# A change to a kernel

A Trainium2 kernel in raw Bass. Each change is traced through the code before it is run; then its result is given, and at the end why.

## The inputs

From the reference program:

~~~python
D_MODEL = 1024
BATCH = 1
SEQ = 2048
DEPTH = 1
N_MIXERS = 4
BLOCK = 128
EPS = 1e-6
SB_HEADS = 16
SB_HEAD_DIM = D_MODEL // SB_HEADS
SB_WIDTH = SB_HEADS * SB_HEAD_DIM
GM_WIDTH = 2 * D_MODEL
GM_CHUNK = 128
GM_GROUPS = 16
CV_WIDTH = 2 * D_MODEL
CV_KERNEL = 31
FX_HEADS = 16
FX_HEAD_DIM = D_MODEL // FX_HEADS
FX_WIDTH = FX_HEADS * FX_HEAD_DIM
kernel_name = "hybrid_sb_gmlp_conv_fox_trunk"
_drawn_inputs = setup_inputs
def setup_inputs(seed: int = 0) -> dict:
    key = jax.random.key(seed)
    ks = iter(jax.random.split(key, 32))
    nA, nB, nC, nD = _layer_counts()
    f32 = jnp.float32
    def nrm(shape, scale):
        return jax.random.normal(next(ks), shape, f32) * scale
    def gain(n, width):
        return 1.0 + nrm((n, width), 0.02)
    d_in = D_MODEL ** -0.5
    return {
        "x": nrm((BATCH, SEQ, D_MODEL), 1.0),
        "a_norm": gain(nA, D_MODEL),
        "a_w_in": nrm((nA, D_MODEL, 4 * SB_WIDTH), d_in),
        "a_w_out": nrm((nA, SB_WIDTH, D_MODEL), SB_WIDTH ** -0.5),
        "b_norm": gain(nB, D_MODEL),
        "b_w_in": nrm((nB, D_MODEL, 3 * GM_WIDTH), d_in),
        "b_v_ln_g": gain(nB, GM_WIDTH),
        "b_v_ln_b": nrm((nB, GM_WIDTH), 0.02),
        "b_w_s": nrm((nB, GM_GROUPS, GM_CHUNK, GM_CHUNK), GM_CHUNK ** -0.5),
        "b_b_s": 1.0 + nrm((nB, GM_GROUPS, GM_CHUNK), 0.1),
        "b_w_out": nrm((nB, GM_WIDTH, D_MODEL), GM_WIDTH ** -0.5),
        "c_norm": gain(nC, D_MODEL),
        "c_w_in": nrm((nC, D_MODEL, 3 * CV_WIDTH), d_in),
        "c_conv_w": nrm((nC, CV_KERNEL, CV_WIDTH), CV_KERNEL ** -0.5),
        "c_conv_b": nrm((nC, CV_WIDTH), 0.02),
        "c_ln_g": gain(nC, CV_WIDTH),
        "c_ln_b": nrm((nC, CV_WIDTH), 0.02),
        "c_w_out": nrm((nC, CV_WIDTH, D_MODEL), CV_WIDTH ** -0.5),
        "d_norm": gain(nD, D_MODEL),
        "d_w_in": nrm((nD, D_MODEL, 4 * FX_WIDTH + FX_HEADS), d_in),
        "d_b_f": 3.0 + nrm((nD, FX_HEADS), 0.5),
        "d_w_out": nrm((nD, FX_WIDTH, D_MODEL), FX_WIDTH ** -0.5),
        "final_norm": 1.0 + nrm((D_MODEL,), 0.02),
    }
def setup_inputs(seed=0):
    import zlib
    import numpy as np
    out = dict(_drawn_inputs(seed))
    spreads = {}
    factors = {'a_norm': 4.658, 'final_norm': 2.825}
    for name, (base, spread) in spreads.items():
        noise = np.random.default_rng([zlib.crc32(name.encode()), seed]).standard_normal(out[name].shape)
        drawn = base * np.exp(spread * noise) if base else spread * noise
        out[name] = __import__('jax').numpy.asarray(drawn.astype(out[name].dtype))
    for name, factor in factors.items():
        out[name] = (out[name] * factor).astype(out[name].dtype)
    return out
~~~

## The kernel

This version passes the check below. Parts that the changes do not touch are left out, as marked.

~~~python
import concourse.bass as bass
from concourse import mybir
from contextlib import ExitStack
F32 = mybir.dt.float32
F32R = mybir.dt.float32r
BF16 = mybir.dt.bfloat16
ALU = mybir.AluOpType
ACT = mybir.ActivationFunctionType
P = 128
S = 2048
D = 1024
H = 16
DH = D // H
KT = D // P
NB = S // P
CH = 512
NC = S // CH
CB = CH // P
EPS = 1e-6
Z_SCALE = DH ** -0.5
def as_f32(ap):
    return ap.bitcast(F32)
def pass_waits(eng, passed):
    eng.sem_inc(passed, 1)
def rms_chain(nc, dve, chain, count, mean_sq, root, recip, tmp):
    def link(ins):
        nonlocal count
        ins.then_inc(chain, 1)
        count = count + 1
        dve.wait_ge(chain, count)
    link(nc.vector.reciprocal(recip, root))
    link(nc.vector.tensor_tensor(tmp, recip, recip, ALU.mult))
    link(nc.vector.tensor_tensor(tmp, tmp, mean_sq, ALU.mult))
    link(nc.vector.tensor_scalar(tmp, tmp, -0.5, 1.5, ALU.mult, ALU.add))
# ... lines 35 to 41 stand in the diff
        def pb(name):
# ... lines 43 to 49 stand in the diff
        norm_row = sb("a_norm_row", [P, D], F32)
        junk = sb("square_junk", [P, D], BF16)
        stg_hi = [sb(f"stage_hi{p}", [P, KT, P], F32R) for p in range(2)]
        stg_lo = [sb(f"stage_lo{p}", [P, KT, P], F32R) for p in range(2)]
        vst = sb("v_stage", [P, 2, CH], F32)
        stat = sb("stat", [P, 2, 5], F32)
        zeros = sb("zeros", [D // CH, CH], F32)
        tp = [[pb(f"hT_ps{p}{q}") for q in range(2)] for p in range(2)]
        vp = [pb(f"v_ps{p}") for p in range(2)]
        s_ident = sem("ident_ready")
# ... lines 60 to 65 stand in the diff
        s_mean = sem("mean_square_ready")
        s_root = sem("root_ready")
        s_chain = sem("rms_chain")
# ... lines 69 to 71 left out
        s_lo = sem("stage_lo_ready")
        s_keep_hi = sem("hT_hi_kept")
        s_keep_lo = sem("hT_lo_kept")
        s_v = sem("v_ready")
        s_vst = sem("v_evacuated")
        s_vout = [sem(f"v_stored{p}") for p in range(2)]
        s_stage = sem("stage_reloaded")
        s_passed = sem("waits_passed_norm")
        s_zero = sem("zero_row")
# ... lines 81 to 106 stand in the diff
                for p in range(2):
                    sp.wait_ge(s_vout[p], 16 * NB)
            @block.gpsimd
            def _(pool):
                nc.gpsimd.memset(ident[:], 0.0).then_inc(s_ident, 1)
# ... lines 112 to 133 stand in the diff
                    act.wait_ge(s_x[p], 8 * (s - p) + 16)
                    if not first:
                        act.wait_ge(s_sumsq, s)
                    nc.scalar.activation(junk[:], xt[:, p, :], ACT.Square,
# ... lines 138 to 141 left out
                def stage_hi(s, p, first):
                    act.wait_ge(s_tr, s + 1)
                    if not first:
                        act.wait_ge(s_v, s - 1)
                        act.wait_ge(s_keep_hi, s - 1)
                    for q in range(2):
                        nc.scalar.activation(stg_hi[p][:, 4 * q:4 * q + 4, :].rearrange("p k t -> p (k t)"),
                                             tp[p][q][:], ACT.Copy).then_inc(s_hi, 1)
                def evacuate(s, p, first):
                    act.wait_ge(s_v, s + 1)
                    if not first:
                        act.wait_ge(s_vout[p], 8 * (s - p))
                    nc.scalar.activation(vst[:, p, :], vp[p][:], ACT.Copy).then_inc(s_vst, 1)
                def store(s, p, rows, half):
# ... lines 156 to 171 stand in the diff
                evacuate(0, 0, True)
                store(0, 0, slice(0, P), 0)
                squares(3, 1)
                root(3, 1)
                stage_hi(2, 0, False)
                evacuate(1, 1, True)
                store(1, 1, slice(P, 2 * P), 0)
                with act.Fori(1, NB // 2 - 1) as i:
                    squares(2 * i + 2, 0)
                    root(2 * i + 2, 0)
                    stage_hi(2 * i + 1, 1, False)
                    evacuate(2 * i, 0, False)
                    store(2 * i, 0, bass.ts(2 * i, P), 0)
                    squares(2 * i + 3, 1)
                    root(2 * i + 3, 1)
                    stage_hi(2 * i + 2, 0, False)
# ... lines 188 to 198 stand in the diff
                        store(NB + 2 * i + p, p, bass.ts(2 * i + p, P), 1)
            @block.vector
            def _(dve):
                def mean(s, p):
                    dve.wait_ge(s_sumsq, s + 1)
                    nc.vector.tensor_scalar(stat[:, p, 1:2], stat[:, p, 0:1], 1.0 / D, EPS, ALU.mult, ALU.add).then_inc(s_mean, 1)
                def normed(s, p):
                    dve.wait_ge(s_root, s + 1)
                    rms_chain(nc, dve, s_chain, CHAIN * s, stat[:, p, 1:2], stat[:, p, 2:3], stat[:, p, 3:4], stat[:, p, 4:5])
                    nc.vector.scalar_tensor_tensor(xt[:, p, :], xt[:, p, :], stat[:, p, 3:4], norm_row[:],
                                                   ALU.mult, ALU.mult).then_inc(s_h, 1)
                def stage_lo(s, p, first):
                    if not first:
                        dve.wait_ge(s_keep_lo, s - 1)
                    for q in range(2):
                        dve.wait_ge(s_hi, 2 * s + q + 1)
                        nc.vector.tensor_tensor(stg_lo[p][:, 4 * q:4 * q + 4, :].rearrange("p k t -> p (k t)"), tp[p][q][:],
                                                as_f32(stg_hi[p][:, 4 * q:4 * q + 4, :].rearrange("p k t -> p (k t)")),
# ... lines 217 to 230 stand in the diff
                keep_hi(1, 1, slice(P, 2 * P))
                with dve.Fori(1, NB // 2 - 1) as i:
                    mean(2 * i + 1, 1)
                    normed(2 * i + 1, 1)
                    stage_lo(2 * i, 0, False)
                    keep_hi(2 * i, 0, bass.ts(2 * i, P))
                    mean(2 * i + 2, 0)
                    normed(2 * i + 2, 0)
                    stage_lo(2 * i + 1, 1, False)
                    keep_hi(2 * i + 1, 1, bass.ts(2 * i + 1, P))
                mean(NB - 1, 1)
                normed(NB - 1, 1)
# ... lines 243 to 255 stand in the diff
                    pe.wait_ge(s_h, s + 1)
                    for k in range(KT):
# ... lines 258 to 277 stand in the diff
                    transposes(2 * i + 1, 1)
                    project(2 * i, 0, False, s_lo, 4 * i + 2)
                    transposes(2 * i + 2, 0)
# ... lines 281 to 298 stand in the diff
        out_lo = [sb(f"out_lo{p}", [P, NC, CH], F32) for p in range(2)]
        va = sb("v_here", [P, D], F32)
# ... lines 301 to 307 stand in the diff
        s_ohi = sem("out_hi_ready")
        s_olo = sem("out_lo_ready")
        s_out = [sem(f"tile_stored{p}") for p in range(2)]
        s_passed = sem("waits_passed_qkg")
# ... lines 312 to 315 left out
        s_dout = sem("dv_stored")
        NT = 3 * KT
        NQK = 2 * KT
# ... lines 319 to 326 stand in the diff
                sp.dma_start(va[:], v_dram[0:P, :]).then_inc(s_va, 16)
                sp.dma_start(vb[:], v_dram[1:P + 1, :]).then_inc(s_va, 16)
                def load_dv(t):
                    sp.dma_start(va[:], v_dram[bass.ds(t * P, P), :]).then_inc(s_va, 16)
                    sp.dma_start(vb[:], v_dram[bass.ds(t * P + 1, P), :]).then_inc(s_va, 16)
                def store_dv(t):
                    sp.wait_ge(s_dlo, t + 2)
# ... lines 334 to 341 stand in the diff
                    sp.wait_ge(s_olo, NC * (t + 1))
                    sp.dma_start(qk_hi[rows, :], out_hi[p][:].rearrange("p c n -> p (c n)")).then_inc(s_out[p], 16)
                    sp.dma_start(qk_lo[rows, :], out_lo[p][:].rearrange("p c n -> p (c n)")).then_inc(s_out[p], 16)
                def store_gate(t, p):
# ... lines 346 to 352 stand in the diff
                        load_dv(2 * i + p + 1)
                        store(2 * i + p, p)
                for p in range(2):
                    load(NQK - 2 + p, p)
                    store_dv(NQK - 2 + p)
                    if p == 0:
                        load_dv(NQK - 1)
                    store(NQK - 2 + p, p)
                with sp.Fori(NQK // 2, NT // 2 - 1) as i:
                    for p in range(2):
                        load(2 * i + p, p)
                        store_gate(2 * i + p, p)
                for p in range(2):
                    store_gate(NT - 2 + p, p)
                for p in range(2):
                    sp.wait_ge(s_out[p], 16 * NQK + 8 * (NT - NQK))
# ... lines 369 to 391 stand in the diff
                        cols = slice(c * CH, (c + 1) * CH)
                        for k in range(KT):
                            for n, (a, b) in enumerate(((w_hi, hT_hi), (w_hi, hT_lo), (w_lo, hT_hi))):
                                last = nc.tensor.matmul(pp[p][c][:], a[p][:, k, :], b[:, k, cols],
                                                        start=(k == 0 and n == 0), stop=(k == KT - 1 and n == 2))
                        last.then_inc(s_pp, 1)
                for p in range(2):
                    tile(p, p, True)
                with pe.Fori(1, NT // 2) as i:
# ... lines 401 to 403 left out
            def _(act):
                def dv_hi(t, rows=P):
                    nc.scalar.activation(dv[0:rows, :, 0, :], va[0:rows, :].rearrange("p (h n) -> p h n", h=H),
                                         ACT.Copy).then_inc(s_dhi, 1)
                def tile_hi(t, p, first, func, stores):
                    def out(c):
                        return out_hi[p][:, c, :].bitcast(F32R) if func == ACT.Copy else out_hi[p][:, c, :]
                    if not first:
                        act.wait_ge(s_out[p], stores)
                    for c in range(NC):
                        act.wait_ge(s_pp, NC * t + c + 1)
                        nc.scalar.activation(out(c), pp[p][c][:], func).then_inc(s_ohi, 1)
                def dv_hi_of(t):
# ... lines 417 to 422 stand in the diff
                    dv_hi_of(p)
                    tile_hi(p, p, True, ACT.Copy, None)
                with act.Fori(1, NQK // 2) as i:
                    for p in range(2):
                        dv_hi_of(2 * i + p)
                        tile_hi(2 * i + p, p, False, ACT.Copy, 32 * i)
                with act.Fori(NQK // 2, NT // 2) as i:
                    for p in range(2):
                        tile_hi(2 * i + p, p, False, ACT.Sigmoid, 16 * i + 16 * NQK // 2)
            @block.vector
            def _(dve):
                def dv_lo(t, rows=P):
                    dve.wait_ge(s_dhi, t + 2)
                    nc.vector.tensor_tensor(dv[0:rows, :, 1, :], va[0:rows, :].rearrange("p (h n) -> p h n", h=H),
                                            as_f32(dv[0:rows, :, 0, :]), ALU.subtract).then_inc(s_dlo, 1)
                def dif(t):
                    dve.wait_ge(s_va, 32 * (t + 1) + 16)
                    nc.vector.tensor_tensor(va[:], vb[:], va[:], ALU.subtract).then_inc(s_dif, 1)
                def tile_lo(t, p, op, stores, first):
                    if not first:
                        dve.wait_ge(s_out[p], stores)
# ... lines 444 to 449 stand in the diff
                    dv_lo(p)
                    tile_lo(p, p, ALU.subtract, None, True)
                with dve.Fori(1, NQK // 2) as i:
                    for p in range(2):
                        dif(2 * i + p)
                        dv_lo(2 * i + p)
                        tile_lo(2 * i + p, p, ALU.subtract, 32 * i, False)
                with dve.Fori(NQK // 2, NT // 2) as i:
# ... lines 458 to 461 left out
STEPS = head_steps()
HS = len(STEPS)
PAIR = 2 * HS
LEAD_SCORES = 8
LEAD_SCAN = 6
LEAD_TURN = 3
RU, RZ, RT, RO = 4, 2, 4, 2
def phase_attention(nc, qk_hi, qk_lo, dv_dram, vb_dram, w_out, o_hi, o_lo, wo_hi, wo_lo, ident):
    with ExitStack() as ctx:
        def sb(name, shape, dt):
            return ctx.enter_context(nc.sbuf_tensor(name, shape, dt))
        def pb(name):
            return ctx.enter_context(nc.psum_tensor(name, [P, CH], F32))
        def sem(name):
            return ctx.enter_context(nc.semaphore(name))
        q_t = [sb(f"q_parts{p}", [P, S], F32R) for p in range(2)]
        kh_t = [sb(f"k_hi_twice{p}", [P, S], F32R) for p in range(2)]
        kl_t = [sb(f"k_lo_twice{p}", [P, S], F32R) for p in range(2)]
        dv_t = [sb(f"dv_head{p}", [P, NB, P], F32R) for p in range(2)]
        vb_t = [sb(f"v_first{p}", [NB, P], F32R) for p in range(2)]
        block_of = sb("block_of_token", [NB, S], F32R)
        u_t = [[sb(f"u{n}_{r}", [P, CH], F32) for r in range(CB)] for n in range(RU)]
        rt_hi = [sb(f"r_turned_hi{n}", [P, CH], F32R) for n in range(RT)]
        rt_lo = [sb(f"r_turned_lo{n}", [P, CH], F32R) for n in range(RT)]
        o_st = [sb(f"o_stage{n}", [P, CH], F32) for n in range(RO)]
        wo_raw = sb("w_out_raw", [P, D], F32)
        unbroken = sb("unbroken", [P, CH], F32)
        z_ps = [pb(f"z_ps{n}") for n in range(RZ)]
# ... lines 490 to 495 stand in the diff
        s_u = sem("u_ready")
        s_r = sem("scan_ready")
        s_t = sem("turned")
        s_hi = sem("r_hi_ready")
        s_lo = sem("r_lo_ready")
# ... lines 501 to 503 left out
        s_passed = sem("waits_passed_attention")
# ... lines 505 to 507 left out
        NLOAD = 6 * 16
# ... lines 509 to 514 left out
        with nc.Block() as block:
            @block.sync
            def _(sp):
                def load(h, p):
                    rows = bass.ds(h * DH, DH)
                    krows = bass.ds(h * DH + D, DH)
                    for half in range(2):
                        part = slice(half * DH, (half + 1) * DH)
# ... lines 523 to 532 stand in the diff
                    pass_waits(sp, s_passed)
                    rows = bass.ds((2 * pairs + p) * DH, DH)
                    sp.dma_start(o_hi[rows, c * CH:(c + 1) * CH], o_st[c % RO][0:DH, :]).then_inc(s_oout[c % RO], 16)
                    sp.dma_start(o_lo[rows, c * CH:(c + 1) * CH], o_st[c % RO][DH:P, :]).then_inc(s_oout[c % RO], 16)
                with sp.Fori(0, H // 2 - 1) as i:
                    for p in range(2):
# ... lines 539 to 544 stand in the diff
                    sp.wait_ge(s_oout[n], 32 * H * NC // 2)
            @block.gpsimd
            def _(pool):
                tmp = as_f32(block_of[:])
# ... lines 549 to 551 left out
                nc.gpsimd.affine_select(out=unbroken[:], in_=unbroken[:], compare_op=ALU.is_ge, fill=0.0, base=0,
                                        pattern=[[-1, CH]], channel_multiplier=1).then_inc(s_const, 1)
# ... lines 554 to 558 left out
                for k in range(KT):
# ... lines 560 to 565 left out
                    nc.gpsimd.tensor_tensor(wo_lo[:, k, :], wo_raw[:], as_f32(wo_hi[:, k, :]), ALU.subtract).then_inc(s_wolo, 1)
            def over_pairs(eng, body):
# ... lines 568 to 570 left out
                body((H // 2 - 1) * PAIR, False, True)
            @block.tensor
            def _(pe):
                def scores(at, m):
                    p, (c, j, r) = (m // HS) % 2, STEPS[m % HS]
                    lo = score_cols(m)
                    tau = slice(c * CH + r * P, c * CH + (r + 1) * P)
                    sig = slice(j * CH + lo, (j + 1) * CH)
# ... lines 579 to 587 stand in the diff
                    unit = (m // CB) % RU
                    for t in range(turn_width(m) // P):
                        lo = t * P if j == c else 0
                        last = nc.tensor.transpose(t_ps[m % RT][:, t * P:(t + 1) * P],
                                                   u_t[unit][t][:, r * P - lo:(r + 1) * P - lo], ident[:])
                    last.then_inc(s_t, 1)
                def scans_for(m):
                    c, j, r = STEPS[m % HS]
                    return m + 1 if j == c else m - r + CB
                def weigh(m):
# ... lines 598 to 600 left out
                    if j == c and r == 0:
                        nc.tensor.matmul(out[:], vb_t[p][:], block_of[:, c * CH:(c + 1) * CH], start=True, stop=False)
                    end = j == NC - 1 and r == CB - 1
                    weights = dv_t[p][:, j * CB + r, :]
                    nc.tensor.matmul(out[:, 0:w], weights, rt_hi[m % RT][:, 0:w], start=False, stop=False)
                    last = nc.tensor.matmul(out[:, 0:w], weights, rt_lo[m % RT][:, 0:w], start=False, stop=end)
# ... lines 607 to 614 stand in the diff
                for m in range(LEAD_TURN):
                    pe.wait_ge(s_r, scans_for(m))
                    turn(m)
                def pair(at, first, last):
                    for n in range(PAIR):
# ... lines 620 to 626 stand in the diff
                            turn(n + LEAD_TURN)
                        pe.wait_ge(s_lo, at + n + 1)
                        weigh(n)
                over_pairs(pe, pair)
            @block.scalar
            def _(act):
                def stick(at, m):
                    w = CH - score_cols(m)
                    act.wait_ge(s_z, at + m + 1)
                    nc.scalar.activation(u_t[(m // CB) % RU][STEPS[m % HS][2]][:, 0:w], z_ps[m % RZ][:, 0:w],
                                         ACT.Sigmoid, scale=-Z_SCALE).then_inc(s_u, 1)
                def hi(at, m):
                    w = turn_width(m)
                    act.wait_ge(s_t, at + m + 1)
                    nc.scalar.activation(rt_hi[m % RT][:, 0:w], t_ps[m % RT][:, 0:w], ACT.Copy).then_inc(s_hi, 1)
# ... lines 642 to 644 left out
                def empty(at, g, first):
                    c, pairs = g % NC, at // PAIR
                    act.wait_ge(s_o, NC * 2 * pairs + g + 1)
                    if not (first and g < RO):
                        act.wait_ge(s_oout[c % RO], 32 * (NC * pairs + g // RO))
                    nc.scalar.activation(o_st[c % RO][:], o_ps[c % RO][:], ACT.Copy).then_inc(s_ost, 1)
# ... lines 651 to 666 left out
            def _(dve):
                def scan(at, m):
# ... lines 669 to 671 left out
                    if j != c:
# ... lines 673 to 675 left out
                        dve.wait_ge(s_r, at + m - CB + 1)
                    dve.wait_ge(s_u, at + m + 1)
                    nc.vector.tensor_tensor_scan(u, u, other, start, ALU.mult, op).then_inc(s_r, 1)
                def lo(at, m):
                    w = turn_width(m)
                    dve.wait_ge(s_hi, at + m + 1)
                    nc.vector.tensor_tensor(rt_lo[m % RT][:, 0:w], t_ps[m % RT][:, 0:w],
                                            as_f32(rt_hi[m % RT][:, 0:w]), ALU.subtract).then_inc(s_lo, 1)
# ... lines 684 to 692 left out
def phase_output(nc, x, final_norm, o_hi, o_lo, g_dram, out, wo_hi, wo_lo):
    with ExitStack() as ctx:
        def sb(name, shape, dt):
            return ctx.enter_context(nc.sbuf_tensor(name, shape, dt))
        def sem(name):
            return ctx.enter_context(nc.semaphore(name))
        GB = 2
# ... lines 700 to 706 left out
        xt = sb("x_again", [P, GB, D], F32)
# ... lines 708 to 710 left out
        yp = [[[ctx.enter_context(nc.psum_tensor(f"y_ps{p}{b}{f}", [P, CH], F32)) for f in range(2)]
# ... lines 712 to 714 left out
        s_x = [sem(f"x_again_loaded{b}") for b in range(GB)]
# ... lines 716 to 727 left out
        with nc.Block() as block:
            @block.sync
            def _(sp):
                sp.dma_start(norm_row[:], final_norm.rearrange("(a n) -> a n", a=1).to_broadcast([P, D])).then_inc(s_norm, 16)
                def load(t, p):
                    for tile, src in ((oa, o_hi), (ob, o_lo), (gt, g_dram)):
                        sp.dma_start(tile[:, p, :, :],
                                     src.rearrange("(k p) t -> p k t", p=P)[:, :, bass.ds(t * GT, GT)]).then_inc(s_in[p], 16)
                def load_x(t, b, first):
                    if not first:
                        sp.wait_ge(s_stored[b], 16 * t)
                    sp.dma_start(xt[:, b, :], x[bass.ds(t * GT + b * P, P), :]).then_inc(s_x[b], 16)
# ... lines 740 to 755 left out
            def _(pe):
                def group(t, p, first):
                    pe.wait_ge(s_mlo, t + 1)
                    for b in range(GB):
# ... lines 760 to 762 left out
                        for f in range(2):
                            cols = slice(f * CH, (f + 1) * CH)
                            for k in range(KT):
                                for n, (a, w) in enumerate(((m_hi, wo_hi), (m_hi, wo_lo), (m_lo, wo_hi))):
                                    last = nc.tensor.matmul(yp[p][b][f][:], a[p][:, k, tok], w[:, k, cols],
                                                            start=(k == 0 and n == 0), stop=(k == KT - 1 and n == 2))
                        last.then_inc(s_y, 1)
# ... lines 770 to 775 left out
            def _(dve):
                def gate(t, p, first):
# ... lines 778 to 782 left out
                    nc.vector.tensor_tensor(m_lo[p][:], oa[:, p], as_f32(m_hi[p][:]), ALU.subtract).then_inc(s_mlo, 1)
                def finish(t, p, b):
                    n = GB * t + b
                    dve.wait_ge(s_y, n + 1)
                    dve.wait_ge(s_x[b], 16 * (t + 1))
                    for f in range(2):
                        cols = slice(f * CH, (f + 1) * CH)
                        last = nc.vector.tensor_tensor(xt[:, b, cols], yp[p][b][f][:], xt[:, b, cols], ALU.add)
                    last.then_inc(s_res, 1)
                    dve.wait_ge(s_sumsq, n + 1)
                    nc.vector.tensor_scalar(stat[:, b, 1:2], stat[:, b, 0:1], 1.0 / D, EPS, ALU.mult, ALU.add).then_inc(s_mean, 1)
# ... lines 794 to 812 left out
            def _(act):
                def hi(t, p):
                    act.wait_ge(s_gated, t + 1)
                    nc.scalar.activation(m_hi[p][:], oa[:, p], ACT.Copy).then_inc(s_mhi, 1)
                def finish(t, b, first=False):
# ... lines 818 to 821 left out
                    nc.scalar.activation(junk[:], xt[:, b, :], ACT.Square, accum_out=stat[:, b, 0:1]).then_inc(s_sumsq, 1)
# ... lines 823 to 825 left out
                    act.dma_start(out[bass.ds(t * GT + b * P, P), :], xt[:, b, :]).then_inc(s_stored[b], 16)
# ... lines 827 to 840 left out
def stick_breaking_layer(nc, x, a_norm, w_v, w_qkg, w_out, final_norm, out):
    def scratch(name, shape, dt):
        return nc.dram_tensor(name, shape, dt, kind="Internal").ap()
    v_dram = scratch("v_rows", [S + 1, D], F32)
    qk_hi = scratch("qk_hi_cols", [2 * D, S], F32)
    qk_lo = scratch("qk_lo_cols", [2 * D, S], F32)
    g_dram = scratch("gate_cols", [D, S], F32)
    dv_dram = scratch("dv_parts_dram", [H, P, NB, P], F32)
    vb_dram = scratch("v_first_dram", [NB, H * P], F32)
    o_hi = scratch("o_hi_cols", [D, S], F32)
    o_lo = scratch("o_lo_cols", [D, S], F32)
    with ExitStack() as ctx:
        ident = ctx.enter_context(nc.sbuf_tensor("ident", [P, P], F32))
# ... lines 854 to 861 stand in the diff
        phase_output(nc, x, final_norm, o_hi, o_lo, g_dram, out, wo_hi, wo_lo)
def kernel(**inputs):
    import numpy as np
# ... lines 865 to 867 left out
    w_v = w_in[:, 2 * D:3 * D].reshape(KT, P, D // CH, CH).transpose(2, 1, 0, 3)
    w_qkg = np.concatenate([w_in[:, :2 * D], w_in[:, 3 * D:]], axis=1).reshape(KT, P, 3 * KT, P).transpose(2, 1, 0, 3)
# ... lines 870 to 883 left out
~~~

## The check

Each version is built for the chip and then run in the instruction-level simulator with its race detector on. The run must end, and the outputs must be finite and agree with the reference within bounds. A version can fail by a data race, a semaphore race, a deadlock, NaN or inf, wrong values, a read of memory that it has not written, or a refusal by the build. The simulator fills memory that was never written with NaN and refuses most reads of bytes that still belong to an earlier tile. The race detector takes semaphore waits and drains, with what follows from them, as order. Queue order serves between TensorE's matmuls and transposes, except in the row-tile case below; on another engine it does not order a compute instruction's write after an earlier compute instruction's read, whatever the distance. It also counts as data races, when nothing orders them, two engines on one PSUM bank and 32-partition quadrant, reads included; two matmuls from different row tiles of one tiling mode into one bank and quadrant; and two Pool instructions in which different Q7 cores both read or both write the same 16 partitions, the cores being counted from each operand's start partition. A wait on an engine's compute instruction covers its earlier compute instructions. Most reads of SBUF or PSUM bytes last written under another tensor's name are refused, padding included.

## Change 1, to the kernel above

~~~diff
--- before.py
+++ after.py
@@ -35,7 +35,7 @@
     link(nc.vector.tensor_tensor(recip, recip, tmp, ALU.mult))
     return count
 CHAIN = 5
-def phase_norm_and_v(nc, x, a_norm, w_v, v_dram, hT_hi, hT_lo, ident):
+def phase_norm_and_v(nc, x, a_norm, w_v, w_qkg, v_dram, hT_hi, hT_lo, ident, raw, s_tile):
     with ExitStack() as ctx:
         def sb(name, shape, dt):
             return ctx.enter_context(nc.sbuf_tensor(name, shape, dt))
@@ -43,7 +43,7 @@
             return ctx.enter_context(nc.psum_tensor(name, [P, CH], F32))
         def sem(name):
             return ctx.enter_context(nc.semaphore(name))
-        w_raw = sb("wv_raw", [P, 2, 2, CH], F32)
+        w_raw = raw[:].rearrange("p a (k n) -> p a k n", k=2)
         w_hi = sb("wv_hi", [P, KT, CH], F32R)
         w_lo = sb("wv_lo", [P, KT, CH], F32R)
         xt = sb("xt", [P, 2, D], F32)
@@ -60,6 +60,7 @@
         s_norm = sem("norm_row_loaded")
         s_x = [sem(f"x_loaded{p}") for p in range(2)]
         s_wraw = [sem(f"wv_raw_loaded{p}") for p in range(2)]
+        s_wused = sem("wv_quarter_used")
         s_whi = sem("wv_hi_ready")
         s_wlo = sem("wv_lo_ready")
         s_sumsq = sem("sum_squares_ready")
@@ -81,26 +82,32 @@
         s_zout = sem("zero_row_stored")
         NPASS = 2
         QW = KT // 2
+        quarter = [slice(2 * q, 2 * q + 2) for q in range(QW)]
         with nc.Block() as block:
             @block.sync
             def _(sp):
                 sp.dma_start(norm_row[:], a_norm.rearrange("(a n) -> a n", a=1).to_broadcast([P, D])).then_inc(s_norm, 16)
-                for p in range(2):
-                    sp.dma_start(xt[:, p, :], x[p * P:(p + 1) * P, :]).then_inc(s_x[p], 16)
+                sp.dma_start(xt[:, 0, :], x[0:P, :]).then_inc(s_x[0], 16)
                 def load_w(n):
                     half, q = n // QW, n % QW
                     if n >= 2:
                         sp.wait_ge(s_wlo, n - 1)
                     sp.dma_start(w_raw[:, n % 2, :, :],
                                  w_v[half, :, 2 * q:2 * q + 2, :]).then_inc(s_wraw[n % 2], 16)
-                for n in range(QW):
-                    load_w(n)
+                load_w(0)
+                load_w(1)
+                sp.dma_start(xt[:, 1, :], x[P:2 * P, :]).then_inc(s_x[1], 16)
+                load_w(2)
+                load_w(3)
                 with sp.Fori(1, NB // 2) as i:
                     for p in range(2):
                         sp.wait_ge(s_tr, 2 * i + p - 1)
                         sp.dma_start(xt[:, p, :], x[bass.ts(2 * i + p, P), :]).then_inc(s_x[p], 16)
                 for n in range(QW, 2 * QW):
                     load_w(n)
+                for p in range(2):
+                    sp.wait_ge(s_wlo, 2 * QW - 1 + p)
+                    sp.dma_start(raw[:, p, :], w_qkg[p].rearrange("p k n -> p (k n)")).then_inc(s_tile[p], 16)
                 sp.wait_ge(s_zero, 1)
                 sp.dma_start(v_dram[S, :].rearrange("(a n) -> a n", n=CH), zeros[:]).then_inc(s_zout, 16)
                 sp.wait_ge(s_zout, 16)
@@ -112,22 +119,6 @@
                 pool.wait_ge(s_ident, 1)
                 nc.gpsimd.affine_select(out=ident[:], in_=ident[:], compare_op=ALU.not_equal, fill=1.0, base=0,
                                         pattern=[[-1, P]], channel_multiplier=1).then_inc(s_ident, 1)
-                def split_w(n):
-                    q = n % QW
-                    pool.wait_ge(s_wraw[n % 2], 16 * (n // 2 + 1))
-                    pool.wait_ge(s_whi, n + 1)
-                    nc.gpsimd.tensor_tensor(w_lo[:, 2 * q:2 * q + 2, :], w_raw[:, n % 2, :, :],
-                                            as_f32(w_hi[:, 2 * q:2 * q + 2, :]), ALU.subtract).then_inc(s_wlo, 1)
-                for n in range(QW):
-                    split_w(n)
-                with pool.Fori(0, NB // 2) as i:
-                    for p in range(2):
-                        pool.wait_ge(s_lo, 4 * i + 2 * p + 2)
-                        pass_waits(pool, s_passed)
-                        nc.gpsimd.tensor_copy(hT_lo[:, :, bass.ts(2 * i + p, P)], as_f32(stg_lo[p][:])).then_inc(s_keep_lo, 1)
-                pool.wait_ge(s_v, NB)
-                for n in range(QW, 2 * QW):
-                    split_w(n)
             @block.scalar
             def _(act):
                 def squares(s, p, first=False):
@@ -156,16 +147,21 @@
                     act.wait_ge(s_vst, s + 1)
                     act.dma_start(v_dram[rows, half * CH:(half + 1) * CH], vst[:, p, :]).then_inc(s_vout[p], 16)
                 def hi_w(n):
-                    q = n % QW
+                    if n >= QW:
+                        if n < 2 * QW - 1:
+                            act.wait_ge(s_wused, n - QW + 1)
+                        else:
+                            act.wait_ge(s_v, NB)
                     act.wait_ge(s_wraw[n % 2], 16 * (n // 2 + 1))
-                    nc.scalar.activation(w_hi[:, 2 * q:2 * q + 2, :], w_raw[:, n % 2, :, :], ACT.Copy).then_inc(s_whi, 1)
+                    nc.scalar.activation(w_hi[:, quarter[n % QW], :], w_raw[:, n % 2, :, :], ACT.Copy).then_inc(s_whi, 1)
                 squares(0, 0, True)
                 root(0, 0)
-                for n in range(QW):
+                hi_w(0)
+                stage_hi(0, 0, True)
+                for n in range(1, QW):
                     hi_w(n)
                 squares(1, 1)
                 root(1, 1)
-                stage_hi(0, 0, True)
                 squares(2, 0)
                 root(2, 0)
                 stage_hi(1, 1, True)
@@ -188,11 +184,12 @@
                     evacuate(2 * i + 1, 1, False)
                     store(2 * i + 1, 1, bass.ts(2 * i + 1, P), 0)
                 stage_hi(NB - 1, 1, False)
-                for s in (NB - 2, NB - 1):
-                    evacuate(s, s % 2, False)
-                    store(s, s % 2, slice(s * P, (s + 1) * P), 0)
+                evacuate(NB - 2, 0, False)
+                store(NB - 2, 0, slice((NB - 2) * P, (NB - 1) * P), 0)
                 for n in range(QW, 2 * QW):
                     hi_w(n)
+                evacuate(NB - 1, 1, False)
+                store(NB - 1, 1, slice((NB - 1) * P, NB * P), 0)
                 with act.Fori(0, NB // 2) as i:
                     for p in range(2):
                         evacuate(NB + 2 * i + p, p, False)
@@ -217,14 +214,21 @@
                                                 ALU.subtract).then_inc(s_lo, 1)
                 def keep_hi(s, p, cols):
                     nc.vector.tensor_copy(hT_hi[:, :, cols], as_f32(stg_hi[p][:])).then_inc(s_keep_hi, 1)
+                def lo_w(n):
+                    dve.wait_ge(s_whi, n + 1)
+                    nc.vector.tensor_tensor(w_lo[:, quarter[n % QW], :], w_raw[:, n % 2, :, :],
+                                            as_f32(w_hi[:, quarter[n % QW], :]), ALU.subtract).then_inc(s_wlo, 1)
                 nc.vector.memset(zeros[:], 0.0).then_inc(s_zero, 1)
                 dve.wait_ge(s_norm, 16)
                 mean(0, 0)
                 normed(0, 0)
+                lo_w(0)
+                stage_lo(0, 0, True)
+                for n in range(1, QW):
+                    lo_w(n)
+                keep_hi(0, 0, slice(0, P))
                 mean(1, 1)
                 normed(1, 1)
-                stage_lo(0, 0, True)
-                keep_hi(0, 0, slice(0, P))
                 mean(2, 0)
                 normed(2, 0)
                 stage_lo(1, 1, True)
@@ -243,13 +247,19 @@
                 for s in (NB - 2, NB - 1):
                     stage_lo(s, s % 2, False)
                     keep_hi(s, s % 2, slice(s * P, (s + 1) * P))
+                def reload(s, p, cols):
+                    dve.wait_ge(s_v, s - 1)
+                    nc.vector.tensor_copy(stg_hi[p][:], as_f32(hT_hi[:, :, cols]))
+                    nc.vector.tensor_copy(stg_lo[p][:], as_f32(hT_lo[:, :, cols])).then_inc(s_stage, 1)
                 dve.wait_ge(s_keep_hi, NB)
                 dve.wait_ge(s_keep_lo, NB)
-                with dve.Fori(0, NB // 2) as i:
-                    for p in range(2):
-                        dve.wait_ge(s_v, NB + 2 * i + p - 1)
-                        nc.vector.tensor_copy(stg_hi[p][:], as_f32(hT_hi[:, :, bass.ts(2 * i + p, P)]))
-                        nc.vector.tensor_copy(stg_lo[p][:], as_f32(hT_lo[:, :, bass.ts(2 * i + p, P)])).then_inc(s_stage, 1)
+                reload(NB, 0, slice(0, P))
+                for n in range(QW, 2 * QW):
+                    lo_w(n)
+                reload(NB + 1, 1, slice(P, 2 * P))
+                with dve.Fori(1, NB // 2) as i:
+                    for p in range(2):
+                        reload(NB + 2 * i + p, p, bass.ts(2 * i + p, P))
             @block.tensor
             def _(pe):
                 def transposes(s, p):
@@ -258,20 +268,23 @@
                         last = nc.tensor.transpose(tp[p][k // 4][:, (k % 4) * P:(k % 4 + 1) * P],
                                                    xt[:, p, k * P:(k + 1) * P], ident[:])
                     last.then_inc(s_tr, 1)
-                def project(s, p, first, staged, count):
+                def project(s, p, first, staged, count, halves=None, leaves=False):
                     pe.wait_ge(staged, count)
                     if not first:
                         pe.wait_ge(s_vst, s - 1)
                     for k in range(KT):
+                        if halves is not None and k % 2 == 0:
+                            pe.wait_ge(s_wlo, halves * QW + k // 2 + 1)
                         for n, (a, b) in enumerate(((stg_hi, w_hi), (stg_hi, w_lo), (stg_lo, w_hi))):
                             last = nc.tensor.matmul(vp[p][:], a[p][:, k, :], b[:, k, :],
                                                     start=(k == 0 and n == 0), stop=(k == KT - 1 and n == 2))
+                        if leaves and k % 2 == 1 and k < KT - 1:
+                            last.then_inc(s_wused, 1)
                     last.then_inc(s_v, 1)
                 pe.wait_ge(s_ident, 2)
                 transposes(0, 0)
+                project(0, 0, True, s_lo, 2, halves=0)
                 transposes(1, 1)
-                pe.wait_ge(s_wlo, QW)
-                project(0, 0, True, s_lo, 2)
                 transposes(2, 0)
                 project(1, 1, True, s_lo, 4)
                 with pe.Fori(1, NB // 2 - 1) as i:
@@ -281,18 +294,19 @@
                     project(2 * i + 1, 1, False, s_lo, 4 * i + 4)
                 transposes(NB - 1, 1)
                 project(NB - 2, 0, False, s_lo, 2 * NB - 2)
-                project(NB - 1, 1, False, s_lo, 2 * NB)
-                pe.wait_ge(s_wlo, 2 * QW)
-                with pe.Fori(0, NB // 2) as i:
+                project(NB - 1, 1, False, s_lo, 2 * NB, leaves=True)
+                project(NB, 0, False, s_stage, 1, halves=1)
+                project(NB + 1, 1, False, s_stage, 2)
+                with pe.Fori(1, NB // 2) as i:
                     for p in range(2):
                         project(NB + 2 * i + p, p, False, s_stage, 2 * i + p + 1)
-def phase_qkg(nc, w_qkg, v_dram, qk_hi, qk_lo, g_dram, dv_dram, vb_dram, hT_hi, hT_lo):
+def phase_qkg(nc, w_qkg, v_dram, qk_hi, qk_lo, g_dram, dv_dram, vb_dram, hT_hi, hT_lo, raw, s_wraw):
     with ExitStack() as ctx:
         def sb(name, shape, dt):
             return ctx.enter_context(nc.sbuf_tensor(name, shape, dt))
         def sem(name):
             return ctx.enter_context(nc.semaphore(name))
-        w_raw = sb("w_raw", [P, 2, KT, P], F32)
+        w_raw = raw[:].rearrange("p a (k n) -> p a k n", k=KT)
         w_hi = [sb(f"w_hi{p}", [P, KT, P], F32R) for p in range(2)]
         w_lo = [sb(f"w_lo{p}", [P, KT, P], F32R) for p in range(2)]
         out_hi = [sb(f"out_hi{p}", [P, NC, CH], F32) for p in range(2)]
@@ -301,7 +315,8 @@
         vb = sb("v_next", [P, D], F32)
         dv = sb("dv_parts", [P, H, 2, DH], F32R)
         pp = [[ctx.enter_context(nc.psum_tensor(f"proj_ps{p}{c}", [P, CH], F32)) for c in range(NC)] for p in range(2)]
-        s_wraw = [sem(f"w_raw_loaded{p}") for p in range(2)]
+        s_whi0 = sem("first_w_hi_ready")
+        s_wlo0 = sem("first_w_lo_ready")
         s_whi = sem("w_hi_ready")
         s_wlo = sem("w_lo_ready")
         s_pp = sem("projection_ready")
@@ -319,8 +334,6 @@
         with nc.Block() as block:
             @block.sync
             def _(sp):
-                for p in range(2):
-                    sp.dma_start(w_raw[:, p, :, :], w_qkg[p]).then_inc(s_wraw[p], 16)
                 sp.dma_start(va[0:NB, :], v_dram[0:S, :].rearrange("(b p) n -> b p n", p=P)[:, 0, :]).then_inc(s_va, 16)
                 sp.wait_ge(s_dlo, 1)
                 sp.dma_start(vb_dram[:], as_f32(dv[0:NB]).rearrange("b h a n -> b (h a n)")).then_inc(s_dout, 16)
@@ -334,8 +347,11 @@
                     pass_waits(sp, s_passed)
                     sp.dma_start(dv_dram[:, :, t, :].rearrange("h p n -> p h n"),
                                  as_f32(dv[:]).rearrange("p h a n -> p h (a n)")).then_inc(s_dout, 16)
-                def load(t, p):
-                    sp.wait_ge(s_wlo, t + 1)
+                def load(t, p, first=False):
+                    if first:
+                        sp.wait_ge(s_wlo0, t + 1)
+                    else:
+                        sp.wait_ge(s_wlo, t - 1)
                     sp.dma_start(w_raw[:, p, :, :], w_qkg[t + 2]).then_inc(s_wraw[p], 16)
                 def store(t, p):
                     rows = bass.ds(t * P, P)
@@ -346,7 +362,12 @@
                     sp.wait_ge(s_olo, NC * (t + 1))
                     sp.dma_start(g_dram[bass.ds((t - NQK) * P, P), :],
                                  out_lo[p][:].rearrange("p c n -> p (c n)")).then_inc(s_out[p], 16)
-                with sp.Fori(0, NQK // 2 - 1) as i:
+                for p in range(2):
+                    load(p, p, True)
+                    store_dv(p)
+                    load_dv(p + 1)
+                    store(p, p)
+                with sp.Fori(1, NQK // 2 - 1) as i:
                     for p in range(2):
                         load(2 * i + p, p)
                         store_dv(2 * i + p)
@@ -369,23 +390,20 @@
                 sp.wait_ge(s_dout, 16 * (NB + 1))
             @block.gpsimd
             def _(pool):
-                def split(t, p, first):
+                def split(t, p):
                     pool.wait_ge(s_wraw[p], 8 * (t - p) + 16)
-                    if not first:
-                        pool.wait_ge(s_pp, NC * (t - 1))
+                    pool.wait_ge(s_pp, NC * (t - 1))
                     pass_waits(pool, s_passed)
                     nc.gpsimd.tensor_copy(w_hi[p][:], w_raw[:, p, :, :]).then_inc(s_whi, 1)
-                    pool.wait_ge(s_whi, t + 1)
+                    pool.wait_ge(s_whi, t - 1)
                     nc.gpsimd.tensor_tensor(w_lo[p][:], w_raw[:, p, :, :], as_f32(w_hi[p][:]), ALU.subtract).then_inc(s_wlo, 1)
-                for p in range(2):
-                    split(p, p, True)
                 with pool.Fori(1, NT // 2) as i:
                     for p in range(2):
-                        split(2 * i + p, p, False)
+                        split(2 * i + p, p)
             @block.tensor
             def _(pe):
                 def tile(t, p, first):
-                    pe.wait_ge(s_wlo, t + 1)
+                    pe.wait_ge(s_wlo0 if first else s_wlo, t + 1 if first else t - 1)
                     for c in range(NC):
                         if not first:
                             pe.wait_ge(s_olo, NC * (t - 2) + c + 1)
@@ -417,6 +435,9 @@
                     act.wait_ge(s_dif, t + 1)
                     act.wait_ge(s_dout, 16 * (t + 1))
                     dv_hi(t)
+                for p in range(2):
+                    act.wait_ge(s_wraw[p], 16)
+                    nc.scalar.activation(w_hi[p][:], w_raw[:, p, :, :], ACT.Copy).then_inc(s_whi0, 1)
                 act.wait_ge(s_va, 16)
                 dv_hi(-1, NB)
                 for p in range(2):
@@ -444,6 +465,9 @@
                     for c in range(NC):
                         dve.wait_ge(s_ohi, NC * t + c + 1)
                         nc.vector.tensor_tensor(out_lo[p][:, c, :], pp[p][c][:], out_hi[p][:, c, :], op).then_inc(s_olo, 1)
+                for p in range(2):
+                    dve.wait_ge(s_whi0, p + 1)
+                    nc.vector.tensor_tensor(w_lo[p][:], w_raw[:, p, :, :], as_f32(w_hi[p][:]), ALU.subtract).then_inc(s_wlo0, 1)
                 dv_lo(-1, NB)
                 for p in range(2):
                     dif(p)
@@ -490,6 +514,7 @@
         t_ps = [pb(f"turn_ps{n}") for n in range(RT)]
         o_ps = [pb(f"o_ps{n}") for n in range(RO)]
         s_qk = [sem(f"qk_loaded{p}") for p in range(2)]
+        s_chunk = [sem(f"first_chunk_loaded{j}") for j in range(NC)]
         s_dv = [sem(f"dv_loaded{p}") for p in range(2)]
         s_const = sem("constants_ready")
         s_z = sem("scores_ready")
@@ -523,10 +548,21 @@
                         sp.dma_start(as_f32(q_t[p][part, :]), (qk_hi, qk_lo)[half][rows, :]).then_inc(s_qk[p], 16)
                         sp.dma_start(as_f32(kh_t[p][part, :]), qk_hi[krows, :]).then_inc(s_qk[p], 16)
                         sp.dma_start(as_f32(kl_t[p][part, :]), qk_lo[krows, :]).then_inc(s_qk[p], 16)
+                def load_v(h, p):
                     sp.dma_start(as_f32(dv_t[p][:]), dv_dram[h]).then_inc(s_dv[p], 16)
                     sp.dma_start(as_f32(vb_t[p][:]), vb_dram[:, bass.ds(h * P, P)]).then_inc(s_dv[p], 16)
-                for p in range(2):
-                    load(p, p)
+                def load_chunk(j):
+                    cols = slice(j * CH, (j + 1) * CH)
+                    for half, src in enumerate((qk_hi, qk_lo)):
+                        sp.dma_start(as_f32(q_t[0][half * DH:(half + 1) * DH, cols]), src[0:DH, cols]).then_inc(s_chunk[j], 16)
+                        for half2 in range(2):
+                            sp.dma_start(as_f32((kh_t, kl_t)[half][0][half2 * DH:(half2 + 1) * DH, cols]),
+                                         src[D:D + DH, cols]).then_inc(s_chunk[j], 16)
+                for j in range(NC):
+                    load_chunk(j)
+                load_v(0, 0)
+                load(1, 1)
+                load_v(1, 1)
                 def store(pairs, g):
                     c, p = g % NC, g // NC
                     sp.wait_ge(s_ost, NC * 2 * pairs + g + 1)
@@ -539,6 +575,7 @@
                         for c in range(NC):
                             store(i, NC * p + c)
                         load(2 * i + 2 + p, p)
+                        load_v(2 * i + 2 + p, p)
                 for g in range(2 * NC):
                     store(H // 2 - 1, g)
                 for n in range(2):
@@ -579,9 +616,13 @@
                     out = z_ps[m % RZ][:, 0:CH - lo]
                     nc.tensor.matmul(out, q_t[p][:, tau], kh_t[p][:, sig], start=True, stop=False)
                     nc.tensor.matmul(out, q_t[p][:, tau], kl_t[p][:, sig], start=False, stop=True).then_inc(s_z, 1)
-                def scores_waits(at, m):
-                    if m % HS == 0:
-                        pe.wait_ge(s_qk[(m // HS) % 2], NLOAD * (at // PAIR + m // PAIR + 1))
+                def scores_waits(at, m, first):
+                    p = (m // HS) % 2
+                    if first and m < NC * CB:
+                        if m % CB == 0:
+                            pe.wait_ge(s_chunk[m // CB], NLOAD)
+                    elif m % HS == 0:
+                        pe.wait_ge(s_qk[p], NLOAD * (at // PAIR + m // PAIR + p))
                     pe.wait_ge(s_u, at + m - RZ + 1)
                 def turn(m):
                     c, j, r = STEPS[m % HS]
@@ -607,8 +648,9 @@
                     if end:
                         last.then_inc(s_o, 1)
                 pe.wait_ge(s_const, 5)
-                pe.wait_ge(s_qk[0], NLOAD)
                 for m in range(LEAD_SCORES):
+                    if m % CB == 0:
+                        pe.wait_ge(s_chunk[m // CB], NLOAD)
                     if m >= RZ:
                         pe.wait_ge(s_u, m - RZ + 1)
                     scores(0, m)
@@ -620,7 +662,7 @@
                         if n % HS == 0:
                             pe.wait_ge(s_dv[n // HS], 32 * (at // PAIR + 1))
                         if n + LEAD_SCORES < PAIR or not last:
-                            scores_waits(at, n + LEAD_SCORES)
+                            scores_waits(at, n + LEAD_SCORES, first)
                             scores(at, n + LEAD_SCORES)
                         if n + LEAD_TURN < PAIR or not last:
                             pe.wait_ge(s_r, at + scans_for(n + LEAD_TURN))
@@ -854,8 +896,10 @@
         with ExitStack() as projections:
             hT_hi = projections.enter_context(nc.sbuf_tensor("hT_hi", [P, KT, S], F32R))
             hT_lo = projections.enter_context(nc.sbuf_tensor("hT_lo", [P, KT, S], F32R))
-            phase_norm_and_v(nc, x, a_norm, w_v, v_dram, hT_hi, hT_lo, ident)
-            phase_qkg(nc, w_qkg, v_dram, qk_hi, qk_lo, g_dram, dv_dram, vb_dram, hT_hi, hT_lo)
+            raw = projections.enter_context(nc.sbuf_tensor("w_raw", [P, 2, D], F32))
+            s_tile = [projections.enter_context(nc.semaphore(f"w_tile_loaded{p}")) for p in range(2)]
+            phase_norm_and_v(nc, x, a_norm, w_v, w_qkg, v_dram, hT_hi, hT_lo, ident, raw, s_tile)
+            phase_qkg(nc, w_qkg, v_dram, qk_hi, qk_lo, g_dram, dv_dram, vb_dram, hT_hi, hT_lo, raw, s_tile)
         wo_hi = ctx.enter_context(nc.sbuf_tensor("wo_hi", [P, KT, D], F32R))
         wo_lo = ctx.enter_context(nc.sbuf_tensor("wo_lo", [P, KT, D], F32R))
         phase_attention(nc, qk_hi, qk_lo, dv_dram, vb_dram, w_out, o_hi, o_lo, wo_hi, wo_lo, ident)
~~~

### Trace

1. Hunks in order.
   - Phase 1 signature: adds `w_qkg`, `raw`, `s_tile`; `w_raw` becomes a view of `raw`; new semaphore `s_wused`.
   - Sync queue: x tile 1 loaded after weight quarters 0 and 1; quarters 2 and 3 follow; two `w_qkg` tiles are prefetched into `raw` with `s_tile[p]`.
   - Pool: 16 lines removed, from `def split_w(n)` to the last `split_w(n)`. They touch `w_lo`, `s_wlo`, `s_lo`, `s_passed`, `hT_lo`, `s_keep_lo`.
   - Scalar: `hi_w` gains waits on `s_wused` and `s_v`; `stage_hi(0, 0, True)` moves after `hi_w(0)`; `evacuate(NB - 1, ...)` moves after the second weight half.
   - Vector: new `lo_w` and `reload`; the start is reordered; the second half reloads around `lo_w`.
   - Tensor: `project` gains `halves` and `leaves`.
   - Phase 2: `raw` and `s_tile` replace its own raw tile; the first two splits move to Scalar and Vector under `s_whi0` and `s_wlo0`.
   - Attention: first-head loads are chunked under `s_chunk[j]`, and `load_v` is split off.
   - Top level: allocates `raw` and `s_tile` beside `hT_hi` and `hT_lo`.

2. Space and form. `raw` is [P, 2, 1024] fp32, 8 KiB per partition. The old `wv_raw` was 2·2·512·4 = 8 KiB and the old `w_raw` was also 8 KiB, one per phase. The peak does not grow. The views split 1024 as 2×512 and 8×128, matching their use.

3. First weights. Quarters 0 and 1 load with no wait. `hi_w(0)` waits `s_wraw[0]` ≥ 16, then raises `s_whi` to 1. `lo_w(0)` waits that, and raises `s_wlo` to 1. `load_w(2)` waits `s_wlo` ≥ 1, so both readers of slot 0 are finished: Vector directly, Scalar through `s_whi`. `hi_w(2)` waits `s_wraw[0]` ≥ 32. `load_w(3)` waits `s_wlo` ≥ 2. Closed. Vector and Scalar operands here all lie in SBUF, which both engines may read and write.

4. Does the reordered start make a cycle? Scalar: `squares(0)`, `root(0)`, `hi_w(0)`, then `stage_hi(0)` waiting `s_tr` ≥ 1. Vector: `mean(0)` and `normed(0)` raise `s_h` to 1, so `transposes(0)` runs, and `s_tr` becomes 1. Vector's `lo_w(0)` needs only `s_whi` ≥ 1, and `stage_lo(0)` needs `s_hi` of 1 and 2. `project(0)` waits `s_lo` ≥ 2, then `s_wlo` ≥ 1 to 4 at k = 0, 2, 4, 6. Scalar's `hi_w(1)` to `hi_w(3)` feed Vector's `lo_w(1)` to `lo_w(3)`. After them, `squares(1)` and `mean(1)` proceed; x tile 1 is queued on Sync ahead of `load_w(2)`. No cycle here.

5. PSUM reuse early. `transposes(2)` writes `tp[0]` after `s_h` ≥ 3. `normed(2)` comes after `stage_lo(0)` on Vector, so its increment covers the Vector read, and that read followed `s_hi` ≥ 2, which covers Scalar's read. Closed.

6. The removed Pool block, taken line by line. What work did it do, and who does it now?
   - `split_w` for quarters 0 to 3 and 4 to 7, incrementing `s_wlo`: replaced by `lo_w` on Vector.
   - The loop between them: `nc.gpsimd.tensor_copy(hT_lo[:, :, bass.ts(2 * i + p, P)], as_f32(stg_lo[p][:])).then_inc(s_keep_lo, 1)`. It copied each low stage into `hT_lo` and incremented `s_keep_lo` once per block, 16 times in all.
   - The hunk goes from 22 lines to 6, and those 6 are three lines around the identity's mask plus the opening of the Scalar block. After the change the Pool body is only the `ident` memset and `affine_select`.

7. Does another engine take over the `hT_lo` copy? Vector's `keep_hi` writes `hT_hi` and increments `s_keep_hi` only. `lo_w` writes `w_lo` and increments `s_wlo`. `reload` reads `hT_lo` and increments `s_stage`. Scalar's `stage_hi`, `evacuate` and `hi_w` increment `s_hi`, `s_vst` and `s_whi`; `store` increments `s_vout`. Tensor increments `s_tr`, `s_v` and `s_wused`. Sync's increments are on loads, the zero row and `s_tile`. The only left-out lines in this phase's engine code are four between `squares` and `stage_hi` on Scalar, the end of `squares` and the definition of `root`; they stand unchanged by the diff. Their uses, `root(s, p)` followed by Vector's wait on `s_root`, place them before the stage `stg_lo` exists for that block. No printed line increments `s_keep_lo`.

8. Who waits on it? `stage_lo`: `if not first: dve.wait_ge(s_keep_lo, s - 1)`. Calls with `first` True are `stage_lo(0, 0, True)` and `stage_lo(1, 1, True)`, which skip it. The first trip of `with dve.Fori(1, NB // 2 - 1) as i`, i = 1, runs `mean(3, 1)`, `normed(3, 1)`, then `stage_lo(2, 0, False)`, so Vector waits `s_keep_lo` ≥ 1. The value is 0 and stays 0. Later would come `s_keep_lo` ≥ 2 and upward, and `dve.wait_ge(s_keep_lo, NB)` for 16.

9. Could that wait be reached without an earlier failure? `mean(3)` needs `s_sumsq` ≥ 4; `squares(3, 1)` on Scalar needs `s_x[1]` ≥ 8·2 + 16 = 32, and Sync's load of block 3 waits `s_tr` ≥ 2, met by `transposes(1)`. Scalar reaches `squares(3, 1)` after `evacuate(0, 0, True)`, which waits `s_v` ≥ 1 from `project(0)`. Each is met. Vector therefore reaches the wait.

10. What stops with it? `s_lo` stays at 4 after blocks 0 and 1. Tensor's loop at i = 1 does `transposes(3, 1)`, then `project(2, 0, False, s_lo, 6)` and waits for 6 for ever. `s_v` stays at 2, so Scalar's `evacuate(2, 0, False)`, needing `s_v` ≥ 3, also stops. Sync's loads of x stop on `s_tr`. The block cannot end.

11. Rest, briefly. `reload` would read `hT_lo`, which no printed line now writes, and phase 2 multiplies by it too; a read of unwritten memory would follow, but only behind the wait `dve.wait_ge(s_keep_lo, NB)`, which is never met. The `s_wused` handoff rises three times in `project(NB - 1, ...)`, at k = 1, 3, 5, and `hi_w(4)` to `hi_w(6)` wait 1 to 3, while `hi_w(7)` waits `s_v` ≥ 16; the counts agree. In attention, each chunk has 6 loads, 96 = `NLOAD`, and `s_qk[0]` is waited with one load fewer than `s_qk[1]`, which agrees with head 0 going through `s_chunk`.

12. Weighing. The removed Pool loop took away the only printed increment of `s_keep_lo` while both kinds of waits on it remain. The stall comes at block 2 of phase 1 on every schedule, ahead of the unwritten read of `hT_lo`, and nothing met earlier was found at fault. The forecast is a hang on Vector in `stage_lo(2, 0, False)`.

Verdict before the run: it deadlocks (chance of passing: 2 in 100).

### Result

The version deadlocked.

~~~text
DeadlockException: Deadlock detected!
simulate(): machine quiescent with 6 timeline(s) still parked — deadlock:
  The program has branches, so an instruction said to be still to come may never run.
  Core 0: DVE is stuck at I-8373 (FusedRegOps, just before kernel.py:212): hT_lo_kept (Sem120) is 0 and must be >= 1. Nothing found on this core adds to it.
  Core 0: PL is stuck at I-922 (EventSemaphore, just after kernel.py:120): barrier_Pool_Activation_PE_DVE_SP_gather (Sem96) is 0 and must be >= 4. ACT I-913 (Drain, just before kernel.py:440) would add 1, but comes 54 instructions after I-181, where ACT is stuck; 15 more instructions would add to it.
  Core 0: ACT is stuck at I-181 (Activation, kernel.py:132): mean_square_ready (Sem112) is 4 and must be >= 5. DVE I-373 (TensorScalarPtr, kernel.py:201) adds 1 on each pass of its loop, and DVE is stuck in that loop at I-8373; 2 more instructions would add to it.
  Core 0: SP is stuck at I-8362 (FusedRegOps, just before kernel.py:105): h_transposed (Sem116) is 4 and must be >= 5. PE I-648 (Matmult, kernel.py:268) adds 1 on each pass of its loop, and PE is stuck in that loop at I-655; 2 more instructions would add to it.
  Core 0: PE is stuck at I-655 (RegisterAlu, just before kernel.py:279): stage_lo_ready (Sem118) is 4 and must be >= 6. DVE I-408 (TensorTensor, kernel.py:212) would add 1, but comes 1 instruction after I-8373, where DVE is stuck; 7 more instructions would add to it.
~~~

## Trying a fix

Step 8 found it: DVE's stop at I-8373 with hT_lo_kept at 0, needing 1, is the wait in `stage_lo(2, 0, False)`. The repair must supply both the `hT_lo` writes and their increments; Pool, the original place, is now idle there.

~~~diff
--- before.py
+++ after.py
@@ -120,4 +120,9 @@
                 nc.gpsimd.affine_select(out=ident[:], in_=ident[:], compare_op=ALU.not_equal, fill=1.0, base=0,
                                         pattern=[[-1, P]], channel_multiplier=1).then_inc(s_ident, 1)
+                with pool.Fori(0, NB // 2) as i:
+                    for p in range(2):
+                        pool.wait_ge(s_lo, 4 * i + 2 * p + 2)
+                        pass_waits(pool, s_passed)
+                        nc.gpsimd.tensor_copy(hT_lo[:, :, bass.ts(2 * i + p, P)], as_f32(stg_lo[p][:])).then_inc(s_keep_lo, 1)
             @block.scalar
             def _(act):
~~~

Pool waits for 2, 4, up to 32 on `s_lo`, copies 16 blocks and raises `s_keep_lo` to `NB`, so `stage_lo` and `reload` proceed with `hT_lo` written. No space is added. The Pool loop needs neither `s_v` nor weights, so it joins no cycle with the second weight half. The `s_wused`, `s_wlo0` and `s_chunk` counts agree; the left-out `head_steps` and a fault first exposed later remain the risk. Chance of passing: 88 in 100.

The patched version passed the check.

The run confirms that the loop's writes and increments close the fault; the patched version was not run on a chip. This is a cure: it adds no order that the kernel before the change lacked, and phase 1's low weight parts are still made on Vector. The forecast's "needs neither `s_v` nor weights" holds only for Pool's own waits: `s_lo` rises after `stage_hi`, which waits on `s_v` from block 2 on, and after `lo_w`. No other printed place needs mending.

## Why change 1 failed

The deciding rule comes from code and message: a wait for more than a count holds cannot end if nothing is left to raise it. Before the change, Pool's copy raised the count once per block, so Vector rewrote `stg_lo` only after Pool had read it. A chip would hang too (not run); the Trainium skill's page on debugging hangs lists unsatisfiable semaphore waits as a usual cause.

The trace in hindsight. The forecast before the first run was right. Steps 6 to 8 decided it: the removed Pool loop was read line by line and the remaining wait found at its first trip.

Step 10 is false where it says "Scalar's `evacuate(2, 0, False)`, needing `s_v` ≥ 3, also stops". In trip i = 1 Scalar first runs `squares(4, 0)` and `root(4, 0)`; the message has it waiting for `mean_square_ready` ≥ 5 at 4, so that evacuation is not reached.

Step 7 passed over four left-out Scalar lines by inference; "Nothing found on this core adds to it" settles that.

To carry over. When work moves from one engine to another and a whole block is deleted, list every increment and every store in the deleted lines. Each needs a new home wherever a wait that counts it, or a read of what it wrote, remains.
